# A change to a kernel

A Trainium2 kernel in raw Bass for eight cores. Each change is traced through the code before it is run; then its result is given, and at the end why.

## The inputs

From the reference program:

~~~python
D_MODEL = 1024
BATCH = 1
SEQ = 1024
DEPTH = 1
PLE_DIM = 256
EPS = 1e-6
RG_WIDTH = 512
RG_BLOCKS = 8
RG_BLOCK_DIM = RG_WIDTH // RG_BLOCKS
RG_CONV = 4
RG_C = 8.0
FOX_HEADS = 8
FOX_HEAD_DIM = 64
FOX_WIDTH = FOX_HEADS * FOX_HEAD_DIM
FOX_QBLOCK = 128
FOX_F_BIAS = 3.0
ML_HEADS = 4
ML_HEAD_DIM = 128
ML_WIDTH = ML_HEADS * ML_HEAD_DIM
ML_CHUNK = 128
ML_F_BIAS = 3.0
MIX_WIDTH = RG_WIDTH + FOX_WIDTH + ML_WIDTH
IN_SIZES = (RG_WIDTH, RG_WIDTH,
            FOX_WIDTH, FOX_WIDTH, FOX_WIDTH, FOX_HEADS, FOX_WIDTH,
            ML_WIDTH, ML_WIDTH, ML_WIDTH, ML_HEADS, ML_HEADS, ML_WIDTH, ML_WIDTH)
IN_WIDTH = sum(IN_SIZES)
kernel_name = "hybrid_rglru_fox_mlstm_parallel_heads"
_drawn_inputs = setup_inputs
def setup_inputs(seed: int = 0) -> dict:
    key = jax.random.key(seed)
    ks = jax.random.split(key, 20)
    def nrm(k, shape, scale):
        return scale * jax.random.normal(k, shape, jnp.float32)
    u = jax.random.uniform(ks[10], (DEPTH, RG_WIDTH), jnp.float32, minval=0.9, maxval=0.999)
    a0 = u ** (1.0 / RG_C)
    rg_lambda = jnp.log(a0) - jnp.log1p(-a0)
    return {
        "x": nrm(ks[0], (BATCH, SEQ, D_MODEL), 1.0),
        "p": nrm(ks[1], (DEPTH, BATCH, SEQ, PLE_DIM), 1.0),
        "norm_g": 1.0 + nrm(ks[2], (DEPTH, D_MODEL), 0.02),
        "w_in": nrm(ks[3], (DEPTH, D_MODEL, IN_WIDTH), D_MODEL ** -0.5),
        "rg_conv_w": nrm(ks[4], (DEPTH, RG_CONV, RG_WIDTH), RG_CONV ** -0.5),
        "rg_conv_b": nrm(ks[5], (DEPTH, RG_WIDTH), 0.01),
        "rg_wa": nrm(ks[6], (DEPTH, RG_BLOCKS, RG_BLOCK_DIM, RG_BLOCK_DIM), RG_BLOCK_DIM ** -0.5),
        "rg_ba": nrm(ks[7], (DEPTH, RG_WIDTH), 0.01),
        "rg_wx": nrm(ks[8], (DEPTH, RG_BLOCKS, RG_BLOCK_DIM, RG_BLOCK_DIM), RG_BLOCK_DIM ** -0.5),
        "rg_bx": nrm(ks[9], (DEPTH, RG_WIDTH), 0.01),
        "rg_lambda": rg_lambda,
        "fox_b_f": FOX_F_BIAS + nrm(ks[11], (DEPTH, FOX_HEADS), 0.5),
        "fox_q_g": 1.0 + nrm(ks[12], (DEPTH, FOX_HEAD_DIM), 0.02),
        "fox_k_g": 1.0 + nrm(ks[13], (DEPTH, FOX_HEAD_DIM), 0.02),
        "ml_b_i": nrm(ks[14], (DEPTH, ML_HEADS), 0.5),
        "ml_b_f": ML_F_BIAS + nrm(ks[15], (DEPTH, ML_HEADS), 0.5),
        "w_out": nrm(ks[16], (DEPTH, MIX_WIDTH, D_MODEL), (MIX_WIDTH ** -0.5) * ((2 * DEPTH) ** -0.5)),
        "ple_norm_g": 1.0 + nrm(ks[17], (DEPTH, D_MODEL), 0.02),
        "w_ple_gate": nrm(ks[18], (DEPTH, D_MODEL, D_MODEL), D_MODEL ** -0.5),
        "w_ple": nrm(ks[19], (DEPTH, PLE_DIM, D_MODEL), 0.5 * PLE_DIM ** -0.5),
    }
def setup_inputs(seed=0):
    import zlib
    import numpy as np
    out = dict(_drawn_inputs(seed))
    spreads = {}
    factors = {'rg_conv_b': 4.632,
     'rg_ba': 64.0,
     'rg_bx': 64.0,
     'fox_b_f': 25.064,
     'fox_q_g': 8.0,
     'fox_k_g': 8.0,
     'ml_b_f': 21.477,
     'ple_norm_g': 64.0}
    for name, (base, spread) in spreads.items():
        noise = np.random.default_rng([zlib.crc32(name.encode()), seed]).standard_normal(out[name].shape)
        drawn = base * np.exp(spread * noise) if base else spread * noise
        out[name] = __import__('jax').numpy.asarray(drawn.astype(out[name].dtype))
    for name, factor in factors.items():
        out[name] = (out[name] * factor).astype(out[name].dtype)
    return out
~~~

## The kernel

This version passes the check below. Parts that the changes do not touch are left out, as marked.

~~~python
from contextlib import ExitStack
import concourse.bass as bass
from concourse import mybir
ALU = mybir.AluOpType
ACT = mybir.ActivationFunctionType
AX_X = mybir.AxisListType.X
F32 = mybir.dt.float32
FR = mybir.dt.float32r
CORES = 8
P = 128
S = 1024
D = 1024
KD = D // P
HALF = 512
NB = S // P
OWN = NB - 1
OWN0 = OWN * P
PLE = 256
KP = PLE // P
EPS = 1e-6
KB = 1024
BIG = 1e30
RG_T = 4
RG_C = 8.0
FOX_H, FOX_D = 8, 64
FOX_R = FOX_D + 1
ML_H = 4
CH = 128
CV = CH + 2
NG = 16
ALL_GROUPS = ("fox_v", "rg_x", "ml_a", "ml_b", "fox_k")
OWN_GROUPS = ("ml_q", "fox_q", "ml_o", "ml_gate", "rg_gate", "fox_gate")
RING, OWN_RING = 10, 4
N_MAIN = KD * len(ALL_GROUPS)
TAIL = [("in", 4, k) for k in range(4, KD)] + [("in", 5, k) for k in range(KD)]
TAIL += [("w_out", r, h) for r in (8, 9, 10, 11, 0, 1, 2, 3, 4, 5) for h in range(2)]
TAIL += [("w_out", r, h) for h in range(2) for r in (6, 7)]
N_TAIL = len(TAIL)
H_ORDER = [i // 2 + KD // 2 * (i % 2) for i in range(KD)]
GATE = [(r, h) for r in H_ORDER[:4] for h in range(2)] + [(r, h) for h in range(2) for r in H_ORDER[4:]]
EARLY, N_LATE = 3, 11
LATE = [("w_gate", r, h) for r, h in GATE[:N_LATE]]
LOW_POOL = (3, 5, 7, 9)
LOW_DVE = tuple(n for n in range(N_LATE) if n not in LOW_POOL)
TAIL += [("w_gate", r, h) for r, h in GATE[N_LATE:]]
T_GATE = N_MAIN + N_TAIL
N_GATE = len(TAIL) - N_TAIL
TAIL_LAST = {3: 1, KD + 3: 2}
SPLIT_AT = {0: (2,), 1: (3,), 3: (4,), 4: (5,), 7: (6, 7), 8: (8,), **{n - 1: (n,) for n in range(10, N_TAIL)}, 9: (9, 10)}
OWN_STEPS = [("in", g, k) for g in range(4) for k in range(KD)] + [("in", 4, k) for k in range(4)]
O_RG, O_PLE = 4 * KD, len(OWN_STEPS)
OWN_STEPS += [("ple", h, k) for h in range(2) for k in range(KP)]
BESIDE = [("own", O_RG + j) for j in range(4)] + [("tail", n) for n in range(N_TAIL)]
N_BESIDE = len(BESIDE) - 4
OWN_LAST = {KD * g + KD - 1: g + 1 for g in range(4)}
OWN_AT = {
    1: {1: 0, 3: 1, 5: 2, 7: 3, 11: 4, 14: 5, 17: 6, 20: 7},
    2: {7 + 3 * i: 8 + i for i in range(KD)},
    3: {},
    4: {**{1 + 3 * i: 16 + i for i in range(KD)}, **{31 + 2 * i: 24 + i for i in range(KD)}},
}
SCORES_AT = (7, 10, 12, 15, 17, 20, 22, 25)
PT_AT = (*SCORES_AT[1:], 28)
AV_AT = (*(i + 1 for i in SCORES_AT[1:]), 30)
EARLY_AT = {9: 0, 14: 1, 19: 2}
LATE_AT = {31: (3,), 32: (4,), 33: (5,), 35: (6,)}
C_NG, C_PG, C_CW, C_CB, C_BA, C_BX, C_LAM, C_QG, C_KG, C_TINY, C_EPS, C_VP = 0, 8, 16, 32, 36, 40, 44, 48, 49, 50, 51, 52
N_PRM = 60
G_BIAS, G_VALID, G_PAD, G_KEEP = 0, 16, 24, 32
N_GC = 96
RD, RA = 12, 14
MD = 8
GD_RAW, GD_LOGS, GD_WEIGHTS, GD_MAXIMA, N_GD = 4, 8, 22, 26, 32
def bc(ap, n):
    return ap.unsqueeze(2).broadcast_to([ap.shape[0], ap.shape[1], n])
def bc1(ap, n):
    return ap.unsqueeze(1).broadcast_to([ap.shape[0], n, ap.shape[1]])
def chunks(group, first=0, end=KD):
    return range(KD * group + first, KD * group + end)
def main_freed(n):
    g, k = divmod(n, KD)
    if n >= N_MAIN:
        i = n - N_MAIN
        return ("last", TAIL_LAST[i]) if i in TAIL_LAST else ("tail", i + 1 - sum(1 for j in TAIL_LAST if j < i))
    if g == 0:
        return ("unit", KD) if k == KD - 1 else ("step", k + 1)
    if g == 1:
        return ("unit", KD + k + 1) if k % 2 else ("step", KD - 1 + k // 2 + 1)
    return ("unit", KD * (g + 1)) if k == KD - 1 else ("step", KD - 1 + RG_T + (KD - 1) * (g - 2) + k + 1)
def own_freed(j):
    if j in OWN_LAST:
        return "unit", OWN_LAST[j]
    return "step", j + 1 - sum(1 for i in OWN_LAST if i < j)
def load_order():
    order = [("main", n) for n in range(KD, RING)] + [("own", j) for j in range(OWN_RING)]
    order += [("main", n + RING) for n in range(KD)]
    for g in range(1, len(ALL_GROUPS)):
        for i in range(NB * KD):
            unit, k = divmod(i, KD)
            if g == 1 and unit % 2 and k in (3, 7):
                order.append(("main", KD + unit - 1 + k // 4 + RING))
            if g > 1 and unit == NB - 1:
                order.append(("main", KD * g + k + RING))
            if i in OWN_AT[g]:
                order.append(("own", OWN_AT[g][i] + OWN_RING))
    order += [("late", n) for n in range(EARLY)]
    for i, (kind, n) in enumerate(BESIDE):
        order.append(("main", N_MAIN + n + RING) if kind == "tail" else ("own", n + OWN_RING))
        if SCORES_AT[-1] <= i < SCORES_AT[-1] + N_LATE - EARLY:
            order.append(("late", EARLY + i - SCORES_AT[-1]))
    order += [("main", N_MAIN + n + RING) for n in range(N_TAIL, len(TAIL))]
    return [(kind, n) for kind, n in order if n < {"main": N_MAIN + len(TAIL), "own": len(OWN_STEPS), "late": N_LATE}[kind]]
def hybrid(nc, io):
    ctx = ExitStack()
    with ctx:
        BASE = 16512
        top = nc.sbuf_usable_end
        ctx.enter_context(nc.sbuf_tensor("arena", [P, (top - BASE - 96) // 4], F32))
        def at(name, shape, dt, off):
            size = 4
            for n in shape[1:]:
                size *= n
            assert BASE + off + size <= top, (name, off, size)
            return nc.alloc_sbuf_tensor_at(name, shape, dt, offset=BASE + off)
        def sem(name):
            return ctx.enter_context(nc.semaphore(name))
        xh = at("xh", [P, KD, S], FR, 0)
        xl = at("xl", [P, KD, S], FR, 32 * KB)
        o = 64 * KB
        main_h = [at(f"main_h{i}", [P, HALF], FR, o + 4 * KB * i) for i in range(RING)]
        main_l = [at(f"main_l{i}", [P, HALF], FR, o + 4 * KB * i + 2 * KB) for i in range(RING)]
        main_raw = [at(f"main_raw{i}", [P, HALF], F32, o + 4 * KB * i + 2 * KB) for i in range(RING)]
        o += 4 * KB * RING
        own_h = [at(f"own_h{i}", [P, HALF], FR, o + 4 * KB * i) for i in range(OWN_RING)]
        own_l = [at(f"own_l{i}", [P, HALF], FR, o + 4 * KB * i + 2 * KB) for i in range(OWN_RING)]
        own_raw = [at(f"own_raw{i}", [P, HALF], F32, o + 4 * KB * i + 2 * KB) for i in range(OWN_RING)]
        o += 4 * KB * OWN_RING
        RK = o
        xraw = [at(f"xraw{n}", [P, HALF], F32, RK + 2 * KB * n) for n in range(2 * KD)]
        zx = [at(f"zx{c}", [P, S], F32, RK + 4 * KB * c) for c in range(3)]
        xc = [at(f"xc{i}", [P, S], F32, RK + (12 + 4 * i) * KB) for i in range(2)]
        ra = at("ra", [P, S], F32, RK + 20 * KB)
        ri = at("ri", [P, S], F32, RK + 24 * KB)
        wad = at("wad", [P, 2, RG_T, P], F32, RK + 28 * KB)
        keys = at("keys", [FOX_R, FOX_H, S], F32, RK)
        late_at = [(28 * KB, 44 * KB), (48 * KB, 52 * KB), (56 * KB, 60 * KB)]
        late_at += [(RK + 4 * KB * i, RK + 4 * KB * i + 2 * KB) for i in range(N_LATE - EARLY)]
        late_h = [at(f"late_h{i}", [P, HALF], FR, a) for i, (a, b) in enumerate(late_at)]
        late_l = [at(f"late_l{i}", [P, HALF], FR, b) for i, (a, b) in enumerate(late_at)]
        late_raw = [at(f"late_raw{i}", [P, HALF], F32, b) for i, (a, b) in enumerate(late_at)]
        RV = RK + 32 * KB
        xn = [at(f"xn{i}", [P, D], F32, RV + 4 * KB * i) for i in range(4)]
        vals = at("vals", [P, NB, HALF], F32, RV)
        yh = [at(f"yh{i}", [P, 4, P], FR, 4 * KB * i) for i in range(3)]
        yl = [at(f"yl{i}", [P, 4, P], FR, 32 * KB + 4 * KB * i) for i in range(3)]
        x_own = [at(f"x_own{h}", [P, HALF], F32, (20 + 4 * h) * KB) for h in range(2)]
        RB = RV + 16 * KB
        wg = at("wg", [P, KD, 96], FR, RB)
        wg_raw = at("wg_raw", [P, KD, NG], F32, RB + 3 * KB)
        gx = at("gx", [96, S], F32, RB + 4224)
        dg = at("dg", [P, NB, P], F32, RB + 8 * KB + 256)
        kn = [at(f"kn{i}", [P, FOX_H, FOX_R], F32, RB + 2112 * i) for i in range(2)]
        sq = at("sq", [P, HALF], F32, RB + 4224)
        tok = at("tok", [P, HALF], F32, RB + 4224 + 2 * KB)
        tokg = at("tokg", [P, HALF], F32, RB + 4224 + 4 * KB)
        probs = at("probs", [P, S], F32, RB)
        probsT = at("probsT", [P, NB, P], F32, RB + 4 * KB)
        mg_t = at("mg_t", [P, HALF], F32, RB + 8 * KB)
        fox_o = at("fox_o", [P, HALF], F32, RB + 10 * KB)
        ht = at("ht", [P, D], F32, RB + 4 * KB)
        th = at("th", [P, D], F32, RB + 8 * KB)
        o = RB + 12 * KB + 256
        cst = at("cst", [P, 4, P], F32, o)
        ident, mask, tri, ones = [cst[:, i, :] for i in range(4)]
        zeros = cst[0:1, :, :].rearrange("p i c -> p (i c)")[:, 1:P + 1]
        prm = at("prm", [P, N_PRM], F32, o + 2 * KB)
        pre = at("pre", [P, 32], F32, o + 2 * KB + 256)
        stat = at("stat", [P, 5, NB], F32, o + 2 * KB + 384)
        rstd, eps_r, half_r, rk_scale, quarter_r = [stat[:, i, :] for i in range(5)]
        x_sums = quarter_r
        o += 2 * KB + 544
        col_c = at("col_c", [P, NB, FOX_H], F32, o)
        col_w = at("col_w", [P, ML_H, OWN], F32, o + 256)
        col_kw = at("col_kw", [P, ML_H, OWN], F32, o + 384)
        w_inter = at("w_inter", [P, ML_H], F32, o + 512)
        den_floor = at("den_floor", [P, ML_H], F32, o + 544)
        hs = at("hs", [P, 4, FOX_H], F32, o + 576)
        fox_max = at("fox_max", [P, FOX_H], F32, o + 704)
        fox_den = at("fox_den", [P, FOX_H], F32, o + 736)
        ml_den = at("ml_den", [P, ML_H], F32, o + 768)
        fin = at("fin", [P, 4], F32, o + 800)
        o += 832
        pT_raw = at("pT_raw", [P, KP, P], F32, o)
        kw = [at(f"kw{i}", [P, 2, CH], F32, o + 1 * KB * i) for i in range(2)]
        vt = [at(f"vt{i}", [P, 2, CV], F32, o + 2 * KB + 1056 * i) for i in range(2)]
        o += 2 * KB + 2112
        ml_qT = at("ml_qT", [P, ML_H, CH], F32, o)
        ml_og = at("ml_og", [P, HALF], F32, o + 2 * KB)
        hT_h = at("hT_h", [P, KD, P], FR, o)
        o += 2 * KB
        gz = at("gz", [P, NG, NB], F32, o)
        gl = at("gl", [P, 12, NB], F32, o + 512)
        gf = at("gf", [P, 12, NB], F32, o + 896)
        gi = at("gi", [P, FOX_H, NB], F32, o + 1280)
        lw = at("lw", [P, ML_H, NB], F32, o + 1536)
        sfx = at("sfx", [P, ML_H, OWN], F32, o + 1664)
        gm = at("gm", [P, 1], F32, o + 1824)
        msp = at("msp", [P, ML_H], F32, o + 1856)
        wi = at("wi", [P, ML_H], F32, o + 1888)
        df = at("df", [P, ML_H], F32, o + 1920)
        o += 2 * KB
        fox_g = at("fox_g", [P, HALF], F32, o)
        ml_c = at("ml_c", [P, 2, CV], F32, o + 2 * KB)
        own_kT = at("own_kT", [P, 2, CH], F32, o + 2 * KB + 1056)
        tsp = at("tsp", [P, ML_H, P], F32, o)
        peak = at("peak", [P, P], F32, o + 2 * KB)
        zr = at("zr", [P, P], F32, o + 2 * KB + 512)
        mxw = at("mxw", [P, 96 + 2 * ML_H], F32, o + 3 * KB)
        o += 4 * KB + 32
        ml_e = at("ml_e", [P, ML_H, CH], F32, o)
        gc = at("gc", [P, N_GC], F32, o)
        y_rg = at("y_rg", [P, RG_T, P], F32, o + 2 * KB)
        pT_h = at("pT_h", [P, KP, P], FR, o + 4 * KB)
        pT_l = at("pT_l", [P, KP, P], FR, o + 5 * KB)
        o += 6 * KB
        rstd_row = at("rstd_row", [P, S], F32, o)
        qT = at("qT", [P, FOX_H, P], F32, o)
        hT_l = at("hT_l", [P, KD, P], FR, o)
        ml_n = at("ml_n", [P, ML_H, CV], F32, o + 4 * KB)
        pS = ctx.enter_context(nc.psum_tensor("pS", [P, 2 * HALF], F32))
        pA0, pA1, pO, pT, pC, pV = [ctx.enter_context(nc.psum_tensor(n, [P, HALF], F32))
                                    for n in ("pA0", "pA1", "pO", "pT", "pC", "pV")]
        pA = [pA0, pA1]
        FOX_K_BANK = [(pA0, pA1, pV)[b % 3] for b in range(NB)]
        V_BANK = [pA0[:, :], pA1[:, :], pO[:, :], pT[:, :], pC[:, :], pV[:, :], pS[:, 0:HALF], pS[:, HALF:]]
        l_prm, l_cst, l_wad, l_gc, l_wg, l_pT, l_xo, l_out = [sem(n) for n in (
            "params_loaded", "consts_loaded", "rg_weights_loaded", "gate_consts_loaded", "gate_weights_loaded", "p_loaded",
            "own_x_loaded", "out_saved")]
        l_x = [sem(f"xT_loaded{n}") for n in range(2 * KD)]
        l_xn = [sem(f"x_loaded{i}") for i in range(4)]
        l_main = [sem(f"weights_loaded{i}") for i in range(RING)]
        l_own = [sem(f"own_weights_loaded{i}") for i in range(OWN_RING)]
        l_late = [sem(f"late_weights_loaded{i}") for i in range(N_LATE)]
        s_oh, s_osp, s_wg = sem("own_weights_hi"), sem("own_weights_split"), sem("gate_weights_split")
        s_mu, s_ms, s_ts = sem("main_unit_done"), sem("main_chunk_used"), sem("tail_chunk_used")
        s_ou, s_os, s_tu = sem("own_unit_done"), sem("own_chunk_used"), sem("tail_unit_done")
        s_rp, s_g, s_rgp = sem("rstd_spread"), sem("gate_rows_done"), sem("rg_gates_done")
        s_gt, s_gs, s_gb = sem("gate_rows_transposed"), sem("gate_sums_done"), sem("ml_max_spread")
        s_qt, s_rgt, s_kt, s_mqt = sem("q_transposed"), sem("rg_gate_transposed"), sem("k_transposed"), sem("ml_qT")
        s_sc, s_pt, s_av = sem("scores_done"), sem("probs_transposed"), sem("fox_head_done")
        s_okt, s_osc, s_oin = sem("own_k_transposed"), sem("own_scores_done"), sem("own_part_done")
        s_st, s_ix, s_yt = sem("ml_state_added"), sem("ml_inter_done"), sem("y_transposed")
        s_wo, s_ht, s_gp, s_pl = sem("w_out_done"), sem("h_transposed"), sem("gate_done"), sem("ple_done")
        s_mh, s_lh = sem("weights_hi"), sem("late_weights_hi")
        s_xh, s_xs, s_row, s_rr = sem("x_hi"), sem("x_squared"), sem("rstd_ready"), sem("rstd_row_saved")
        s_kr, s_pe, s_ga, s_gc = sem("k_rms"), sem("param_act"), sem("gate_act"), sem("gate_cols_saved")
        s_gx = sem("gate_rows_saved")
        s_ci, s_ra, s_vs, s_ea = sem("rg_conv_begun"), sem("rg_act"), sem("values_saved"), sem("ml_exponents_done")
        s_sq, s_ka, s_qs, s_ot = sem("squares_done"), sem("keys_saved_act"), sem("qT_saved"), sem("own_gate_act")
        s_tr = sem("own_T_saved")
        s_ex, s_p1 = sem("probs_done"), sem("probsT_saved_act")
        s_mv, s_mc, s_kTs, s_ins = sem("ml_v_ready"), sem("ml_state_saved"), sem("own_kT_saved"), sem("own_part_saved")
        s_pTh, s_yh = sem("pT_hi"), sem("y_hi")
        s_hs, s_hq, s_hh, s_th = sem("h_rms"), sem("h_sumsq"), sem("hT_hi"), sem("gate_tanh")
        s_msp, s_lsp, s_lsd = sem("weights_split"), sem("late_weights_split"), sem("late_weights_split_dve")
# ... lines 266 to 290 left out
        def slot(what):
            kind, n = what
            if kind == "late":
                return late_h[n], late_l[n]
            return (main_h[n % RING], main_l[n % RING]) if kind == "main" else (own_h[n % OWN_RING], own_l[n % OWN_RING])
# ... lines 296 to 360 left out
            def step(bank, st_h, st_l, mv_h, mv_l, first, last):
                mm(bank, st_h, mv_h, start=first, stop=False)
                mm(bank, st_h, mv_l, start=False, stop=False)
                return mm(bank, st_l, mv_h, start=False, stop=last)
            def half(h):
                return slice(h * HALF, (h + 1) * HALF)
# ... lines 367 to 382 left out
            def rstd_rows():
                pe.wait_ge(l_cst, 16)
                pe.wait_ge(s_dg, 1)
                for h, bank in enumerate((pT, pC)):
                    pe.wait_ge(s_vs, 4 + h)
                    mm(bank[:, :], ones, dg[:, 4 * h:4 * h + 4, :].rearrange("p b t -> p (b t)"), start=True, stop=True)\
                        .then_inc(s_rp, 1)
            def own(j):
                pe.wait_ge(s_osp, j + 1)
                hi, lo = slot(("own", j))
                _, a, b = OWN_STEPS[j]
                if b == 0:
                    pe.wait_ge(*((s_vs, 3), (s_ot, 1), (s_kn, 1), (s_ot, 2), (s_og, 1))[a])
                last = step(pO[:, :], xh[:, b, OWN0:], xl[:, b, OWN0:], hi[:, :], lo[:, :], b == 0, b == KD - 1)
                last.then_inc(s_ou if j in OWN_LAST else s_os, 1)
# ... lines 398 to 418 left out
            def ple_step(h, k):
                j = O_PLE + KP * h + k
                pe.wait_ge(s_osp, j + 1)
                if k == 0:
                    pe.wait_ge(*((s_fo, 5), (s_yl, 4))[h])
                if h == 0 and k == 0:
                    pe.wait_ge(s_pTl, 1)
                hi, lo = slot(("own", j))
                last = step((pO, pV)[h][:, :], pT_h[:, k, :], pT_l[:, k, :], hi[:, :], lo[:, :], k == 0, k == KP - 1)
                if k == KP - 1:
                    last.then_inc(s_pl, 1)
# ... lines 430 to 466 left out
            def rg_gates(c, h):
                if c == 0 and h == 0:
                    pe.wait_ge(l_wad, 16)
                    pe.wait_ge(s_vs, NB)
                pe.wait_ge(s_cv, 6 * c + 3 * h + 3)
                for gate in range(2):
                    if h:
                        pe.wait_ge(s_ra, RA * c + 1 + gate)
                    elif c:
                        pe.wait_ge(s_ra, RA * (c - 1) + 3 + gate)
                    mm(pS[:, half(gate)], wad[:, gate, c, :], xc[c % 2][:, half(h)], start=True, stop=True).then_inc(s_rgp, 1)
            def gate_rows():
                pe.wait_ge(s_wg, 3)
                pe.wait_ge(s_rr, 2)
                pe.wait_ge(s_vs, 6)
                for h, bank in enumerate((pC, pV)):
                    for k in range(KD):
                        mm(bank[0:96, :], wg[:, k, :], xh[:, k, half(h)], start=(k == 0), stop=False)
                        last = mm(bank[0:96, :], wg[:, k, :], xl[:, k, half(h)], start=False, stop=(k == KD - 1))
                    last.then_inc(s_g, 1)
            def gate_columns():
                pe.wait_ge(s_gx, 2)
                for b in range(NB):
                    last = mm(pV[:, 2 * NG * b:2 * NG * (b + 1)], gx[:, b * P:(b + 1) * P], ident[0:96, 0:2 * NG], start=True, stop=True)
                last.then_inc(s_gt, 1)
            def gate_sums():
                pe.wait_ge(s_gd, GD_LOGS)
                logs = gf[:, :, :].rearrange("p c b -> p (c b)")
                mm(pV[:, 0:64], tri, logs[:, 0:64], start=True, stop=False)
                mm(pV[:, 0:64], ones, gi[:, :, :].rearrange("p c b -> p (c b)"), start=False, stop=True)
                mm(pV[:, 64:96], tri, logs[:, 64:96], start=True, stop=True)
                mm(pV[:, 96:128], ones, logs[:, 64:96], start=True, stop=True).then_inc(s_gs, 1)
            def gate_maxima():
                pe.wait_ge(s_gd, GD_WEIGHTS)
                tp(pV[0:96, 128:256], mxw[:, 0:96], ident)
                tp(pV[0:96, 256:384], mxw[:, ML_H:96 + ML_H], ident).then_inc(s_gs, 1)
            def gate_spread():
                pe.wait_ge(s_gd, GD_MAXIMA)
                pe.wait_ge(s_rr, 2)
                mm(pT[:, :], ones[0:ML_H, :], tsp[0:ML_H, :, :].rearrange("p h t -> p (h t)"), start=True, stop=True)
                mm(pV[:, 384:388], ones[0:ML_H, :], msp[0:ML_H, :], start=True, stop=True)
                mm(pV[:, 388:392], peak[0:ML_H, :], ident[0:ML_H, 0:ML_H], start=True, stop=True).then_inc(s_gb, 1)
            def q_transposes(r):
                pe.wait_ge(s_kn, 1)
                pe.wait_ge(*((s_ins, 1) if r == 0 else (s_qs, 1)))
                for i in range(4):
                    last = tp(pT[0:FOX_R, i * P:(i + 1) * P], kn[0][:, 4 * r + i, :], ident)
                last.then_inc(s_qt, 1)
            def four_transposes(src, after, count):
                for wait in after:
                    pe.wait_ge(*wait)
                for i in range(4):
                    last = tp(pT[:, i * P:(i + 1) * P], src[:, i * P:(i + 1) * P], ident)
                last.then_inc(count, 1)
            def k_transposes(b):
                pe.wait_ge(s_kn, b + 2)
                for r in range(2):
                    if b == 0:
                        pe.wait_ge(s_ra, RA * (RG_T - 1) + 3 + r)
                    else:
                        pe.wait_ge(*((s_ka, b) if r == 0 else (s_kd, b)))
                    for i in range(4):
                        last = tp(pS[0:FOX_R, (4 * r + i) * P:(4 * r + i + 1) * P], kn[(b + 1) % 2][:, 4 * r + i, :], ident)
                    last.then_inc(s_kt, 1)
            def scores(h):
                if h == 0:
                    pe.wait_ge(s_ka, NB)
                    pe.wait_ge(s_kd, NB)
                    pe.wait_ge(s_qs, 2)
                else:
                    pe.wait_ge(s_ex, h)
                mm(pS[:, half(0)], qT[0:FOX_R, h, :], keys[:, h, half(0)], start=True, stop=True)
                mm(pS[:, half(1)], qT[0:FOX_R, h, :], keys[:, h, half(1)], start=True, stop=False)
                mm(pS[:, OWN0:], ident, mask, start=False, stop=True).then_inc(s_sc, 1)
            def probs_transposes(h, r):
                pe.wait_ge(s_ex, h + 1)
                if r == 0:
                    pe.wait_ge(*((s_p0, h) if h else (s_md, 4)))
                else:
                    pe.wait_ge(*((s_p1, h) if h else (s_mc, 2)))
                for i in range(4):
                    j = 4 * r + i
                    last = tp((pT, pC)[r][:, i * P:(i + 1) * P], probs[:, j * P:(j + 1) * P], ident)
                last.then_inc(s_pt, 1)
            def fox_head(h):
                pe.wait_ge(s_p0, h + 1)
                pe.wait_ge(s_p1, h + 1)
                if h == 0:
                    pe.wait_ge(s_vs, NB)
                    pe.wait_ge(s_yl, 1)
                if h == 4:
                    pe.wait_ge(s_yr, 1)
                at, cols = slice(h % 4 * FOX_D, (h % 4 + 1) * FOX_D), slice(h * FOX_D, (h + 1) * FOX_D)
                for j in range(NB):
                    last = mm((pV, pO)[h // 4][:, at], probsT[:, j, :], vals[:, j, cols], start=(j == 0), stop=(j == NB - 1))
                last.then_inc(s_av, 1)
            def own_k_transposes(q, after):
                pe.wait_ge(s_mk, NB * q + 1)
                pe.wait_ge(*after)
                for i in range(2):
                    last = tp(pT[:, i * P:(i + 1) * P], kw[0][:, i, :], ident)
                last.then_inc(s_okt, 1)
            def own_scores(q, after):
                pe.wait_ge(s_kTs, q + 1)
                pe.wait_ge(*after)
                for i in range(2):
                    last = mm(pT[:, i * P:(i + 1) * P], own_kT[:, i, :], ml_qT[:, 2 * q + i, :], start=True, stop=True)
                last.then_inc(s_osc, 1)
            def own_part(q, after):
                pe.wait_ge(s_oe, q + 1)
                pe.wait_ge(s_mv, NB * q + 1)
                pe.wait_ge(*after)
                for i in range(2):
                    last = mm(pT[:, i * CV:(i + 1) * CV], own_kT[:, i, :], vt[0][:, i, :], start=True, stop=True)
                last.then_inc(s_oin, 1)
# ... lines 582 to 596 left out
            def inter(q, after):
                pe.wait_ge(s_mc, q + 1)
                pe.wait_ge(*after)
                for i in range(2):
                    last = mm(pT[:, i * CV:(i + 1) * CV], ml_qT[:, 2 * q + i, :], ml_c[:, i, :], start=True, stop=True)
                last.then_inc(s_ix, 1)
            def ml_y_transposes():
                pe.wait_ge(s_md, 2 * MD)
                pe.wait_ge(s_kn, NB + 1)
                for i in range(ML_H):
                    last = tp(pV[:, i * P:(i + 1) * P], ml_n[:, i, 0:CH], ident)
                last.then_inc(s_yt, 1)
            def rg_gate_transposes():
                pe.wait_ge(s_og, 3)
                for i in range(4):
                    last = tp(pO[:, i * P:(i + 1) * P], mg_t[:, i * P:(i + 1) * P], ident)
                last.then_inc(s_rgt, 1)
            def fox_y_transposes(r):
                pe.wait_ge(s_fo, 3 * r + 3)
                if r:
                    pe.wait_ge(s_yl, 3)
                for i in (2 * r, 2 * r + 1):
                    last = tp(pV[:, i * P:(i + 1) * P], fox_o[:, i * P:(i + 1) * P], ident)
                last.then_inc(s_yt, 1)
            def phase(g, blocks, extra):
                for i in range(NB * KD):
                    unit, k = divmod(i, KD)
                    for job in extra.get(i, ()):
                        job()
                    if g == 1:
                        rg_step(unit, k)
                    else:
                        main(g, unit, k, blocks[unit])
                    if i in OWN_AT[g]:
                        own(OWN_AT[g][i])
# ... lines 632 to 684 left out
            def h_transposes(r):
                pe.wait_ge(s_h, r + 1)
                for i in range(4):
                    k = 4 * r + i
                    last = tp((pT, pC)[r][:, i * P:(i + 1) * P], ht[:, k * P:(k + 1) * P], ident)
                last.then_inc(s_ht, 1)
# ... lines 691 to 709 left out
        def _(act):
            af = nc.scalar.activation
            def half(h):
                return slice(h * HALF, (h + 1) * HALF)
            act.dma_start(prm[:, :], io["prm"]).then_inc(l_prm, 16)
            nc.scalar.preload_act_table_set("natural_log_exp_and_others")
            def main_hi(*chunks):
                for n in chunks:
                    i = n % RING
                    act.wait_ge(l_main[i], 16 * (n // RING + 1))
                    af(main_h[i][:, :], main_raw[i][:, :], ACT.Copy).then_inc(s_mh, 1)
# ... lines 721 to 745 left out
            def values(b):
                act.wait_ge(s_mu, b + 1)
                af(vals[:, b, :], V_BANK[b], ACT.Identity, scale=rstd[:, b:b + 1]).then_inc(s_vs, 1)
# ... lines 749 to 755 left out
            def rg_conv(c):
                if c > 1:
                    act.wait_ge(s_rd, RD * (c - 2) + 11)
                for h in range(2):
                    act.wait_ge(s_zx, 2 * c + h + 1)
                    af(xc[c % 2][:, half(h)], zx[c % 3][:, half(h)], ACT.Identity, bias=prm[:, C_CB + c:C_CB + c + 1],
                       scale=prm[:, C_CW + 12 + c:C_CW + 13 + c]).then_inc(s_ci, 1)
            def rg_sigmoids(c):
                for h in range(2):
                    for gate, (to, bias) in enumerate(((ra, C_BA), (ri, C_BX))):
                        act.wait_ge(s_rgp, 4 * c + 2 * h + gate + 1)
                        if c == 0 and h == 0 and gate == 0:
                            act.wait_ge(s_pd, 2)
                        if c and h == 0 and gate == 0:
                            act.wait_ge(s_rd, RD * (c - 1) + 11)
                        af(to[:, half(h)], pS[:, half(gate)], ACT.Tanh, bias=prm[:, bias + c:bias + c + 1], scale=0.5)\
                            .then_inc(s_ra, 1)
            def rg_decays(c):
                if c == 0:
                    act.wait_ge(s_pd, 15)
                for h in range(2):
                    act.wait_ge(s_rd, RD * c + 1 + 2 * h)
                    af(zx[c % 3][:, half(h)], ra[:, half(h)], ACT.Tanh, scale=pre[:, 24 + c:25 + c]).then_inc(s_ra, 1)
                for h in range(2):
                    act.wait_ge(s_ra, RA * c + 5 + h)
                    af(ra[:, half(h)], ra[:, half(h)], ACT.Exp, scale=pre[:, 28 + c:29 + c]).then_inc(s_ra, 1)
            def rg_logs(c):
                nc.scalar.preload_act_table_set("natural_log_exp_and_others")
                for h in range(2):
                    act.wait_ge(s_rd, RD * c + 2 + 2 * h)
                    act.wait_ge(s_ra, RA * c + 5 + h)
                    af(ri[:, half(h)], zx[c % 3][:, half(h)], ACT.Ln, bias=prm[:, C_TINY:C_TINY + 1], scale=2.0)\
                        .then_inc(s_ra, 1)
                    act.wait_ge(s_ra, RA * c + 9 + 2 * h)
                    af(zx[c % 3][:, half(h)], zx[c % 3][:, half(h)], ACT.Ln, bias=cst[:, 3, 0:1]).then_inc(s_ra, 1)
            def rg_roots(c):
                for h in range(2):
                    act.wait_ge(s_rd, RD * c + 6 + h)
                    af(ri[:, half(h)], ri[:, half(h)], ACT.Exp, scale=0.5).then_inc(s_ra, 1)
# ... lines 795 to 830 left out
            def squares(bank, count, value, n):
                act.wait_ge(count, value)
                if n:
                    act.wait_ge(s_kq, 2 * n - 1)
                af(sq[:, :], bank[:, :], ACT.Square).then_inc(s_sq, 1)
            def inverse_roots(n):
                rs = hs[:, 2 * (n % 2) + 1, :]
                act.wait_ge(s_kq, 2 * n + 2)
                if n > 1:
                    act.wait_ge(s_kn, n - 1)
                af(rs, hs[:, 2 * (n % 2), :], ACT.Ln).then_inc(s_kr, 1)
                act.wait_ge(s_kr, 2 * n + 1)
                af(rs, rs, ACT.Exp, scale=-0.5).then_inc(s_kr, 1)
            def gate_parts(done, bank, value, tanh):
                act.wait_ge(*done)
                af(value[:, :], bank[:, :], ACT.Identity, scale=r_own).then_inc(s_ot, 1)
                af(tanh[:, :], bank[:, :], ACT.Tanh, scale=half_r[:, OWN:OWN + 1]).then_inc(s_ot, 1)
            def queries_out(r):
                act.wait_ge(s_qt, r + 1)
                act.wait_ge(s_pd, 15)
                af(qT[0:FOX_R, 4 * r:4 * r + 4, :].rearrange("p h t -> p (h t)"), pT[0:FOX_R, :], ACT.Identity,
                   scale=pre[0:FOX_R, 0:1]).then_inc(s_qs, 1)
            def keys_out(b):
                act.wait_ge(s_kt, 2 * b + 1)
                if b == 0:
                    act.wait_ge(s_rd, RD * RG_T)
                af(keys[:, 0:4, b * P:(b + 1) * P], pS[0:FOX_R, 0:HALF].rearrange("p (h t) -> p h t", t=P), ACT.Copy)\
                    .then_inc(s_ka, 1)
            def ml_values(q, unit):
                act.wait_ge(s_mu, (2 + q) * NB + unit + 1)
                if unit == 2:
                    act.wait_ge(s_oin, q + 1)
                elif unit > 2 or q:
                    act.wait_ge(s_st, OWN * q + unit - 2 if unit > 2 else OWN - 1 + unit)
                else:
                    act.wait_ge(s_vo, 1)
                b = OWN if unit == 0 else unit - 1
                af(vt[unit % 2][:, :, 0:CH], pA[unit % 2][:, 2 * CH:].rearrange("p (h e) -> p h e", e=CH), ACT.Identity,
                   scale=rstd[:, b:b + 1]).then_inc(s_mv, 1)
            def probabilities(h):
                act.wait_ge(s_nm, h + 1)
                act.wait_ge(*((s_pt, 2 * h) if h else (s_kt, 2 * NB)))
                af(probs[:, :], pS[:, :], ACT.Exp, bias=fox_max[:, h:h + 1], accum_out=fox_den[:, h:h + 1])\
                    .then_inc(s_ex, 1)
            def probs_out(h):
                act.wait_ge(s_pt, 2 * h + 2)
                if h:
                    act.wait_ge(s_av, h)
                af(probsT[:, 4:8, :].rearrange("p j t -> p (j t)"), pC[:, :], ACT.Copy).then_inc(s_p1, 1)
            def own_keys_out(q):
                act.wait_ge(s_okt, q + 1)
                af(own_kT[:, :, :].rearrange("p h t -> p (h t)"), pT[:, 0:2 * CH], ACT.Copy).then_inc(s_kTs, 1)
            def own_part_out(q):
                act.wait_ge(s_oin, q + 1)
                af(ml_n[:, 2 * q:2 * q + 2, :].rearrange("p h e -> p (h e)"), pT[:, 0:2 * CV], ACT.Copy).then_inc(s_ins, 1)
            def state_out(q):
                act.wait_ge(s_st, OWN * (q + 1))
                if q:
                    act.wait_ge(s_ix, 1)
                af(ml_c[:, :, :].rearrange("p h e -> p (h e)"), pC[:, 0:2 * CV], ACT.Copy).then_inc(s_mc, 1)
            def y_out(wait, to, bank):
                act.wait_ge(*wait)
                af(to.rearrange("p e t -> p (e t)"), bank, ACT.Copy).then_inc(s_yh, 1)
# ... lines 894 to 952 left out
            def late_hi(*chunks):
                for n in chunks:
                    act.wait_ge(l_late[n], 16)
                    af(late_h[n][:, :], late_raw[n][:, :], ACT.Copy).then_inc(s_lh, 1)
            for i in range(N_BESIDE):
# ... lines 958 to 968 left out
                if i == 34:
                    y_out((s_yt, 3), yh[1][:, 2:4, :], pV[:, 2 * P:])
                main_hi(*(N_MAIN + n for n in SPLIT_AT.get(i, ())))
                if i in EARLY_AT:
                    late_hi(EARLY_AT[i])
                if i == 11:
                    act.wait_ge(s_og, 2)
# ... lines 976 to 1012 left out
        def _(dve):
            v = nc.vector
            stt = v.scalar_tensor_tensor
            def half(h):
                return slice(h * HALF, (h + 1) * HALF)
# ... lines 1018 to 1022 left out
            def main_lo(*chunks):
                for n in chunks:
                    i = n % RING
                    dve.wait_ge(s_mh, n + 1)
                    v.tensor_tensor(main_l[i][:, :], main_raw[i][:, :], main_h[i][:, :], ALU.subtract).then_inc(s_msp, 1)
            steps = [0]
            def small(ins):
                steps[0] += 1
                ins.then_inc(s_pd, 1)
                dve.wait_ge(s_pd, steps[0])
# ... lines 1033 to 1075 left out
            def rg_input(u):
                c, h = divmod(u, 2)
                dve.wait_ge(s_mu, NB + u + 1)
                dve.wait_ge(s_rr, h + 1)
                v.tensor_tensor(zx[c % 3][:, half(h)], pA[h][:, :], rstd_row[:, half(h)], ALU.mult).then_inc(s_zx, 1)
            def rg_conv(c, h):
                dve.wait_ge(s_ci, 2 * c + 1 + h)
                for j in range(1, 4):
                    if j > 1:
                        dve.wait_ge(s_cv, 6 * c + 3 * h + j - 1)
                    lo, hi = (j, HALF) if h == 0 else (HALF, S)
                    tap = C_CW + 4 * (3 - j) + c
                    stt(xc[c % 2][:, lo:hi], zx[c % 3][:, lo - j:hi - j], prm[:, tap:tap + 1], xc[c % 2][:, lo:hi],
                        ALU.mult, ALU.add).then_inc(s_cv, 1)
            def rg_gate(c):
                for h in range(2):
                    dve.wait_ge(s_ra, RA * c + 1 + 2 * h)
                    v.tensor_scalar(ra[:, half(h)], ra[:, half(h)], -1.0, 1.0, ALU.max, ALU.add)\
                        .then_inc(s_rd, 1)
                    dve.wait_ge(s_ra, RA * c + 2 + 2 * h)
                    stt(xc[c % 2][:, half(h)], ri[:, half(h)], 1.0, xc[c % 2][:, half(h)], ALU.add, ALU.mult)\
                        .then_inc(s_rd, 1)
            def rg_starts(c):
                dve.wait_ge(s_ra, RA * c + 8)
                starts = ra[:, :].rearrange("p (b t) -> p b t", t=P)[:, :, 0]
                v.tensor_tensor(starts, starts, prm[:, C_VP:C_VP + NB], ALU.mult).then_inc(s_rd, 1)
            def rg_quotients(c):
                for h in range(2):
                    dve.wait_ge(s_ra, RA * c + 10 + 2 * h)
                    v.tensor_tensor(ri[:, half(h)], ri[:, half(h)], zx[c % 3][:, half(h)], ALU.subtract).then_inc(s_rd, 1)
            def rg_scan(c):
                for h in range(2):
                    dve.wait_ge(s_ra, RA * c + 13 + h)
                    x_c = xc[c % 2][:, half(h)]
                    stt(x_c, x_c, 0.5, ri[:, half(h)], ALU.mult, ALU.mult).then_inc(s_rd, 1)
                    dve.wait_ge(s_rd, RD * c + 8 + 2 * h)
                    z = zx[c % 3]
                    v.tensor_tensor_scan(z[:, half(h)], ra[:, half(h)], x_c, z[:, HALF - 1:HALF] if h else 0.0,
                                         ALU.mult, ALU.add).then_inc(s_rd, 1)
                dve.wait_ge(s_rd, RD * c + 11)
                v.tensor_copy(y_rg[:, c, :], zx[c % 3][:, OWN0:]).then_inc(s_rd, 1)
            gd = [0]
            def gate(ins):
                gd[0] += 1
                ins.then_inc(s_gd, 1)
                dve.wait_ge(s_gd, gd[0])
# ... lines 1122 to 1126 left out
            def gates_raw():
                dve.wait_ge(s_gt, 1)
                dve.wait_ge(l_gc, 16)
                parts = pV[:, 0:2 * NG * NB].rearrange("p (b c) -> p c b", c=2 * NG)
                gate(v.tensor_copy(gz[:, :, :], parts[:, NG:, :]))
                gate(v.tensor_tensor(gz[:, :, :], parts[:, 0:NG, :], gz[:, :, :], ALU.add))
                gate(v.tensor_tensor(gz[:, :, :], gz[:, :, :], bc1(rstd, NG), ALU.mult))
                gate(v.tensor_tensor(gz[:, :, :], gz[:, :, :], bc(gc[:, G_BIAS:G_BIAS + NG], NB), ALU.add))
            def gates_logs():
                dve.wait_ge(s_ga, 3)
                gate(stt(gf[:, :, :], gz[:, 0:12, :], 0.0, gl[:, :, :], ALU.min, ALU.subtract))
                gate(v.tensor_tensor(gf[:, :, :], gf[:, :, :], bc1(valid, 12), ALU.mult))
                fox = gf[:, 0:FOX_H, :].rearrange("p c b -> p (c b)")
                through = gi[:, :, :].rearrange("p c b -> p (c b)")
                gate(v.tensor_tensor_scan(through, gc[:, G_KEEP:G_KEEP + 64], fox, 0.0, ALU.mult, ALU.add))
                gate(v.tensor_tensor(through, through, fox, ALU.subtract))
# ... lines 1143 to 1156 left out
            def gates_maxima():
                dve.wait_ge(s_gs, 2)
                dve.wait_ge(s_init, 1)
                gate(v.tensor_reduce(gm[0:ML_H, :], pV[0:ML_H, 128:256], AX_X, ALU.max))
                gate(v.tensor_tensor_scan(peak[0:ML_H, :], zr[0:ML_H, :], pV[0:ML_H, 256:384], gm[0:ML_H, :], ALU.add, ALU.max))
                gate(v.tensor_tensor(tsp[0:ML_H, :, :], bc1(peak[0:ML_H, :], ML_H), bc(ident[0:ML_H, 0:ML_H], P), ALU.mult))
                gate(v.tensor_scalar(msp[0:ML_H, :], ident[0:ML_H, 0:ML_H], gm[0:ML_H, :], None, ALU.mult))
            def gates_exponents():
                dve.wait_ge(s_gb, 1)
                v.tensor_tensor(ml_e[:, :, :], pT[:, :].rearrange("p (h t) -> p h t", t=P), bc(lw[:, :, OWN], P), ALU.max)\
                    .then_inc(s_eb, 1)
                m, t_own = pV[:, 384:388], pV[:, 388:392]
                gate(v.tensor_copy(wi[:, :], m))
                gate(v.tensor_copy(df[:, :], t_own))
                gate(v.tensor_tensor(df[:, :], df[:, :], within[:, :, OWN], ALU.add))
                gate(v.tensor_scalar(df[:, :], df[:, :], -1.0, 88.0, ALU.mult, ALU.min))
                gate(v.tensor_tensor(earlier, earlier, bc(wi[:, :], OWN), ALU.subtract))
                gate(v.tensor_tensor(wi[:, :], wi[:, :], t_own, ALU.subtract))
            def col_weights():
                dve.wait_ge(s_gc, 1)
                v.tensor_tensor(col_kw[:, :, :], col_w[:, :, :], bc1(rk_scale[:, 0:OWN], ML_H), ALU.mult)
                dve.wait_ge(s_ea, ML_H)
                v.tensor_tensor(ml_e[:, :, :], ml_e[:, :, :], bc1(tri, ML_H), ALU.mult).then_inc(s_ed, 1)
# ... lines 1180 to 1244 left out
            def keys_out(b):
                dve.wait_ge(s_kt, 2 * b + 2)
                v.tensor_copy(keys[:, 4:8, b * P:(b + 1) * P], pS[0:FOX_R, HALF:].rearrange("p (h t) -> p h t", t=P))\
                    .then_inc(s_kd, 1)
            def maxima(h):
                m = fox_max[:, h:h + 1]
                dve.wait_ge(s_sc, h + 1)
                v.tensor_reduce(m, pS[:, :], AX_X, ALU.max).then_inc(s_mx, 1)
                dve.wait_ge(s_mx, h + 1)
                v.tensor_scalar(m, m, -1.0, None, ALU.mult).then_inc(s_nm, 1)
            def probs_out(h):
                dve.wait_ge(s_pt, 2 * h + 1)
                if h:
                    dve.wait_ge(s_av, h)
                v.tensor_copy(probsT[:, 0:4, :].rearrange("p j t -> p (j t)"), pT[:, :]).then_inc(s_p0, 1)
            def weight_scores(q):
                dve.wait_ge(s_osc, q + 1)
                dve.wait_ge(s_ed, 1)
                v.tensor_tensor(own_kT[:, :, :], pT[:, 0:2 * P].rearrange("p (h t) -> p h t", t=P),
                                ml_e[:, 2 * q:2 * q + 2, :], ALU.mult).then_inc(s_oe, 1)
            def y_low(n, to, bank, high):
                dve.wait_ge(s_yh, n + 1)
                v.tensor_tensor(to.rearrange("p e t -> p (e t)"), bank, high.rearrange("p e t -> p (e t)"), ALU.subtract)\
                    .then_inc(s_yl, 1)
            def ml_sum(q):
                dve.wait_ge(s_ix, q + 1)
                dve.wait_ge(s_ins, q + 1)
                for i in range(2):
                    hh = 2 * q + i
                    stt(ml_n[:, hh, :], pT[:, i * CV:(i + 1) * CV], w_inter[:, hh:hh + 1], ml_n[:, hh, :], ALU.mult,
                        ALU.add).then_inc(s_md, 1)
# ... lines 1276 to 1343 left out
            def fox_out(r):
                heads, cols = slice(4 * r, 4 * r + 4), slice(2 * P * r, 2 * P * r + 2 * P)
                dve.wait_ge(s_ex, 4 * r + 4)
                v.reciprocal(fox_den[:, heads], fox_den[:, heads]).then_inc(s_fo, 1)
                dve.wait_ge(s_fo, 3 * r + 1)
                dve.wait_ge(s_av, 4 * r + 4)
                v.tensor_tensor(fox_o[:, cols].rearrange("p (h d) -> p h d", d=FOX_D), (pV, pO)[r][:, 0:2 * P].rearrange(
                    "p (h d) -> p h d", d=FOX_D), bc(fox_den[:, heads], FOX_D), ALU.mult).then_inc(s_fo, 1)
                dve.wait_ge(s_fo, 3 * r + 2)
                stt(fox_o[:, cols], fox_o[:, cols], 0.5, fox_g[:, cols], ALU.mult, ALU.mult).then_inc(s_fo, 1)
            def late_lo(*chunks):
                for n in chunks:
                    dve.wait_ge(s_lh, n + 1)
                    v.tensor_tensor(late_l[n][:, :], late_raw[n][:, :], late_h[n][:, :], ALU.subtract).then_inc(s_lsd, 1)
            for i in range(N_BESIDE):
# ... lines 1359 to 1386 left out
                if i == 34:
                    y_low(3, yl[1][:, 2:4, :], pV[:, 2 * P:], yh[1][:, 2:4, :])
                main_lo(*(N_MAIN + n for n in SPLIT_AT.get(i, ())))
                if i in EARLY_AT:
                    late_lo(EARLY_AT[i])
                if i == 35:
                    late_lo(4, 6)
# ... lines 1394 to 1413 left out
def build_program(bacc):
    nc = bacc("TRN2", target_bir_lowering=False, num_devices=CORES)
    shapes = {"xT": [D, S], "x": [NB, P, D], "gc": [P, N_GC], "pT": [PLE, P], "prm": [P, N_PRM], "cst": [P, 4, P],
              "wad": [P, 2, RG_T, P], "w_gates": [P, KD, NG], "w_all": [len(ALL_GROUPS), D, HALF],
              "w_own": [len(OWN_GROUPS), D, HALF], "w_out": [12 * P, D], "w_gate": [D, D], "w_ple": [PLE, D]}
    io = {name: nc.dram_tensor(f"in_{name}", shape, F32, kind="ExternalInput").ap() for name, shape in shapes.items()}
    io["out"] = nc.dram_tensor("out", [P, D], F32, kind="ExternalOutput").ap()
    hybrid(nc, io)
    return nc
def kernel(x, p, norm_g, w_in, rg_conv_w, rg_conv_b, rg_wa, rg_ba, rg_wx, rg_bx, rg_lambda, fox_b_f, fox_q_g, fox_k_g,
# ... lines 1424 to 1441 left out
    def columns(a):
        return np.asarray(a).reshape(-1, P).T
    def head(a):
        out = np.zeros((P, 1), f32)
        out[:FOX_D, 0] = np.asarray(a)[0]
        return out
# ... lines 1448 to 1459 left out
    for c in range(CORES):
# ... lines 1461 to 1465 left out
        before = np.zeros((P, NB), f32)
# ... lines 1467 to 1469 left out
        gc = np.tile(np.concatenate([gate_bias, valid, (valid - 1.0) * BIG, keep.ravel()]).astype(f32), (P, 1))
# ... lines 1471 to 1479 left out
~~~

## The check

Each version is built for the chip and then run in the instruction-level simulator with its race detector on. The run must end, and the outputs must be finite and agree with the reference within bounds. A version can fail by a data race, a semaphore race, a deadlock, NaN or inf, wrong values, a read of memory that it has not written, or a refusal by the build. The simulator fills memory that was never written with NaN and refuses most reads of bytes that still belong to an earlier tile.

## Change 1, to the kernel above

~~~diff
--- before.py
+++ after.py
@@ -46,7 +46,7 @@
 T_GATE = N_MAIN + N_TAIL
 N_GATE = len(TAIL) - N_TAIL
 TAIL_LAST = {3: 1, KD + 3: 2}
-SPLIT_AT = {0: (2,), 1: (3,), 3: (4,), 4: (5,), 7: (6, 7), 8: (8,), **{n - 1: (n,) for n in range(10, N_TAIL)}, 9: (9, 10)}
+SPLIT_AT = {0: (2,), 1: (3,), 3: (4,), 4: (5,), 7: (6, 7), 10: (8, 9), 11: (10,), 12: (11, 12), **{n - 1: (n,) for n in range(13, N_TAIL)}}
 OWN_STEPS = [("in", g, k) for g in range(4) for k in range(KD)] + [("in", 4, k) for k in range(4)]
 O_RG, O_PLE = 4 * KD, len(OWN_STEPS)
 OWN_STEPS += [("ple", h, k) for h in range(2) for k in range(KP)]
@@ -62,7 +62,7 @@
 SCORES_AT = (7, 10, 12, 15, 17, 20, 22, 25)
 PT_AT = (*SCORES_AT[1:], 28)
 AV_AT = (*(i + 1 for i in SCORES_AT[1:]), 30)
-EARLY_AT = {9: 0, 14: 1, 19: 2}
+EARLY_AT = {14: 0, 17: 1, 19: 2}
 LATE_AT = {31: (3,), 32: (4,), 33: (5,), 35: (6,)}
 C_NG, C_PG, C_CW, C_CB, C_BA, C_BX, C_LAM, C_QG, C_KG, C_TINY, C_EPS, C_VP = 0, 8, 16, 32, 36, 40, 44, 48, 49, 50, 51, 52
 N_PRM = 60
~~~

### Trace

1. Hunk 1 rewrites `SPLIT_AT`, the table from iteration to tail chunks that ACT (`main_hi`, `s_mh`) and DVE (`main_lo`, `s_msp`) split into ring slots `main_h`/`main_l`. Hunk 2 rewrites `EARLY_AT`: late chunks 0 and 1 move from iterations 9 and 14 to 14 and 17, touching `late_h`, `late_l`, `s_lh`, `s_lsd`.

2. Constants. `N_MAIN` = 8·5 = 40. `TAIL` holds 4 + 8 + 20 + 4 = 36 entries when `N_TAIL` is taken, so `N_TAIL` = 36 and `N_BESIDE` = 40 − 4 = 36. Then `GATE[N_LATE:]` adds 16 − 11 = 5 chunks, giving main chunks up to 80.

3. The old table, expanded: 0:2, 1:3, 3:4, 4:5, 7:6 and 7, 8:8, then the comprehension gives 9:10, 10:11, ... 34:35, and the last entry `9: (9, 10)` replaces 9:10. Chunks 2 to 35 each appear once.

4. The new table, expanded. The literal first gives 10:(8, 9), 11:(10,), 12:(11, 12). Then `**{n - 1: (n,) for n in range(13, N_TAIL)}` follows. Its first trip, n = 13, has key 12. Does it add to the tuple or replace it? A later key in a Python dict display replaces the earlier value, so key 12 becomes `(13,)`. A middle trip is 19:(20,), the last is 34:(35,). Chunks 11 and 12 occur under no key. Unlike the old text, the special entry stands before the expansion and loses.

5. Can another line split them? Both engine loops use `SPLIT_AT.get(i, ())`. Other code beside these lines is partly left out; no printed call covers tail 11 or 12. Main numbers 51 and 52 are therefore dropped.

6. ACT counts. `main_hi` increments `s_mh` once per call. Assuming chunks through 50 were split in order, `s_mh` = 51 after iteration 11. At iteration 12 it handles 53 and `s_mh` becomes 52. At 13 it handles 54, giving 53; at 14, 55, giving 54.

7. DVE counts. At iteration 12 `main_lo(53)` does `dve.wait_ge(s_mh, n + 1)`, which is 54. That value arrives only after ACT finishes chunk 55 at iteration 14. DVE is thus held two chunks behind ACT. At iteration 13 it needs 55, which is chunk 56 on ACT at iteration 15.

8. Can ACT always run two iterations ahead? `probabilities(h)` waits `s_nm, h + 1`, which DVE's `maxima(h)` raises, and `SCORES_AT` puts scores 3 at iteration 15. If ACT calls it before `main_hi` at 15 and DVE calls `maxima(3)` in its iteration 15, DVE stands at 13 awaiting `s_mh` 55 while ACT awaits `s_nm` 4: a cycle. The placement of those calls is left out, so this early cycle is likely rather than proved.

9. Is there a stop independent of placement? Each split chunk adds one to `s_mh`, and two are missing. For the last ones, chunk 80's low part would need `s_mh` 81 while at most 79 increments exist. The gate chunks' calls are unseen, but within the loop alone chunk 75 at iteration 34 needs 76 and has 74 by then; iteration 35 has no `SPLIT_AT` key. The missing two would have to come from gate chunks, whose own low parts are again two short. Nothing printed repairs the offset, so DVE ends in a wait that cannot be met.

10. PE's side. PE's wait for a tail chunk is left out; by the pattern of `own` it is on `s_msp`. If DVE does pass chunk 53, `s_msp` reaches 52 and PE could take tail 11 from slot 51 % 10 = 1. There `main_h[1]` still holds chunk 41 and `main_raw[1]` is the load of 51, for which no printed line waits on `l_main[1]`. The Trainium skill on DMA says only the full completion semaphore shows that data landed, so that read may be unordered with the load. This is a possible data race ahead of the hang, depending on how far ACT gets.

11. Hunk 2. Late 0, 1, 2 still go in order, so `s_lh` reaches 1, 2, 3 as `late_lo` expects `n + 1`. Slots come from `late_at`, one per chunk, with no reuse among them. Delaying the reads of landed raw data overwrites nothing earlier. This hunk closes on the unchanged order 0, 1, 2.

12. Weighing. The dropped chunks 11 and 12 are certain. The `s_mh` shortfall makes DVE wait for increments never issued, and probably already around iterations 12 to 15 through `s_nm`. The race on slot 1, or wrong sums, would need ACT and PE to run on far enough. A deadlock is forecast, with a data race as the second candidate.

Verdict before the run: it deadlocks (chance of passing: 3 in 100).

### Result

The version read memory that it had not written, or went out of bounds.

~~~text
RuntimeError: Attempt to read data for sbuf tensor main_l1_62 (id: 20) accessed memory that's potentially conflicting with
  - main_raw1_72 (line 124, 
~~~

## Trying a fix

Steps 4 and 10 found it: key 12 loses chunks 11 and 12, and slot 1 then holds unsplit main chunk 51. The message, cut after line 124, names that slot: `main_l1` is read over bytes of `main_raw1`. The table must list 11 and 12 before 13.

~~~diff
--- before.py
+++ after.py
@@ -47,5 +47,5 @@
 N_GATE = len(TAIL) - N_TAIL
 TAIL_LAST = {3: 1, KD + 3: 2}
-SPLIT_AT = {0: (2,), 1: (3,), 3: (4,), 4: (5,), 7: (6, 7), 10: (8, 9), 11: (10,), 12: (11, 12), **{n - 1: (n,) for n in range(13, N_TAIL)}}
+SPLIT_AT = {0: (2,), 1: (3,), 3: (4,), 4: (5,), 7: (6, 7), 10: (8, 9), 11: (10,), 12: (11, 12, 13), **{n - 1: (n,) for n in range(14, N_TAIL)}}
 OWN_STEPS = [("in", g, k) for g in range(4) for k in range(KD)] + [("in", 4, k) for k in range(4)]
 O_RG, O_PLE = 4 * KD, len(OWN_STEPS)
~~~

Keys are now distinct, and chunks 2 to 35 appear once in ascending order, so each `s_mh` and `s_msp` count again names its chunk. The delay of 8 to 10 and the late chunks stays. If PE follows `BESIDE`, as is likely, tail chunk n is used at iteration n + 4, so 8 is still split before its use at 12. The remaining risk is a cycle through left-out waits, which seems small. Chance of passing: 88 in 100.

The patched version passed the check.

The patch cures the fault. The run confirms that chunks 2 to 35, each split once, pass the check; it was not run on a chip. The delays of chunks 8 to 12 and both moves in `EARLY_AT` stay, but no run tested `EARLY_AT` alone. PE's use of chunk n at iteration n + 4 was a guess at left-out lines, which the pass does not prove.

## Why change 1 failed

`s_mh` and `s_msp` count splits and do not name chunks, so chunk 53's split likely gives PE the count due from 51. The old table was safe because `9: (9, 10)` stood after the expansion and included the chunk it displaced. A chip would be harmed: if PE's left-out tail code uses `step`, it would add two products with the old high part of chunk 41 and one with the unsplit data of chunk 51 into one sum.

The trace in hindsight. Steps 4 to 7 found the overwritten key and the counts correctly; only step 6's "once per call" is loose, since `main_hi` adds one per chunk and a call may take two. Step 12 went wrong: it let the shortage of step 9 and the unproved cycle of step 8 decide the forecast, without comparing either stop with the point at which the miscounted increment releases PE for chunk 51. Step 9's arithmetic holds (74 of the 76 needed at iteration 34), but that stop lies far beyond chunk 51.

Step 8's earlier cycle asks for ACT to stop at iteration 15. Step 6 already had ACT reach 54 at iteration 14, which is enough for DVE to raise `s_msp` to 52.

Step 10 reached the failing read but called it only a possible race with the load. `main_l` and `main_raw` share the offset `o + 4 * KB * i + 2 * KB`, so a read through `main_l` meets bytes last written through `main_raw` even after the load has landed. The message shows the simulator refusing such a read. The later deadlock was never reached in a run, and the patched version lacks it, since no chunk is dropped.

To carry over. When a schedule table built from literals and a `**` expansion is edited, list its final keys and check that each chunk occurs once, in the order in which the counts are used. If one is missing and the semaphore only counts, first follow the consumer that the next chunk's increment releases too early, before looking for the final shortage.
